# A change to a kernel

A Trainium2 kernel in raw Bass for eight cores. Each change is traced through the code before it is run; then its result is given, and at the end why.

## The inputs

From the reference program:

~~~python
D_MODEL = 1024
BATCH = 8
SEQ = 4096
DEPTH = 1
DEC_BATCH = 128
DEC_SEQ = 8
PAST_LEN = 16384
PAGE_SIZE = 128
MIX_WIDTH = D_MODEL
HG_WIDTH = MIX_WIDTH // 2
HG_EXPAND = 128
HG_HEADS = HG_WIDTH // HG_EXPAND
HG_DK = HG_EXPAND
HG_DV = HG_WIDTH // HG_HEADS
HG_CHUNK = 32
SWA_WIDTH = MIX_WIDTH - HG_WIDTH
SWA_HEAD_DIM = 64
SWA_Q_HEADS = SWA_WIDTH // SWA_HEAD_DIM
SWA_KV_HEADS = 2
SWA_GROUP = SWA_Q_HEADS // SWA_KV_HEADS
WINDOW = 128
SWA_SCALE = SWA_HEAD_DIM ** -0.5
D_FF = 4 * D_MODEL
EPS = 1e-6
IN_SPLITS = (HG_WIDTH, HG_WIDTH, HG_WIDTH, HG_WIDTH,
             SWA_Q_HEADS * SWA_HEAD_DIM, SWA_KV_HEADS * SWA_HEAD_DIM, SWA_KV_HEADS * SWA_HEAD_DIM)
N_IN = sum(IN_SPLITS)
kernel_name = 'hymba_hgrn2_swa_sink_decoder_step'
def setup_inputs(seed: int = 0) -> dict:
    key = jax.random.key(seed)
    ks = jax.random.split(key, 16)
    WB = min(WINDOW, PAST_LEN)
    nrm = jax.random.normal
    f32 = jnp.float32
    return {
        'x_prompt': nrm(ks[0], (BATCH, SEQ, D_MODEL), f32),
        'x_sample': nrm(ks[1], (DEC_BATCH, DEC_SEQ, D_MODEL), f32),
        'state_hgrn': 0.5 * nrm(ks[2], (DEPTH, DEC_BATCH, HG_HEADS, HG_DK, HG_DV), f32),
        'cache_swa_k': nrm(ks[3], (DEPTH, DEC_BATCH, WB, SWA_KV_HEADS, SWA_HEAD_DIM), f32),
        'cache_swa_v': nrm(ks[4], (DEPTH, DEC_BATCH, WB, SWA_KV_HEADS, SWA_HEAD_DIM), f32),
        'ln_mix': 1.0 + 0.02 * nrm(ks[5], (DEPTH, D_MODEL), f32),
        'w_in': nrm(ks[6], (DEPTH, D_MODEL, N_IN), f32) * D_MODEL ** -0.5,
        'lb_logits': 0.1 * nrm(ks[7], (DEPTH + 1, HG_HEADS * HG_DK), f32),
        'hg_norm': 1.0 + 0.02 * nrm(ks[8], (DEPTH, HG_DV), f32),
        'sinks': nrm(ks[9], (DEPTH, SWA_Q_HEADS), f32),
        'w_out': nrm(ks[10], (DEPTH, MIX_WIDTH, D_MODEL), f32) * MIX_WIDTH ** -0.5,
        'ln_mlp': 1.0 + 0.02 * nrm(ks[11], (DEPTH, D_MODEL), f32),
        'w_up': nrm(ks[12], (DEPTH, D_MODEL, D_FF), f32) * D_MODEL ** -0.5,
        'w_down': nrm(ks[13], (DEPTH, D_FF, D_MODEL), f32) * D_FF ** -0.5,
        'ln_final': 1.0 + 0.02 * nrm(ks[14], (D_MODEL,), f32),
    }
~~~

## The kernel

This version passes the check below. Parts that the changes do not touch are left out, as marked.

~~~python
import numpy as np
import concourse.bass as bass
import concourse.mybir as mybir
from concourse.bass_utils import run_bass_kernel_spmd
F32 = mybir.dt.float32
BF16 = mybir.dt.bfloat16
U32 = mybir.dt.uint32
AF = mybir.ActivationFunctionType
ALU = mybir.AluOpType
AXX = mybir.AxisListType.X
NCORES = 8
D = 1024
NT = 32
G = 4
NG = NT // G
SMP = NG
NCH = 24
EPS = 1e-6
NST = 6
NXB = 4
NS0 = 6
NEG = -1.0e30
ZQ, ZG, ZF, ZS, ZV, ZK, WO, WU, WD = 0, 1, 2, 3, 4, 5, 6, 8, 16
FRONT_SLOTS = (0, 1)
MLP_SLOTS = (2, 3, 4, 5)
FIRST_SLOT = {ZF: 5, ZQ: 0, ZG: 1, ZS: 2, ZK: 3, ZV: 4, WO: 6, WO + 1: 7}
LATE_STORE = (WU + 2, WU + 3, WD + 1, WD + 4, WU + 5, WU + 7, WD + 3, WD + 6)
BY_COLUMN = (ZQ, ZG, ZF, ZS) + tuple(range(WU, WD))
class Signal:
    def __init__(self, nc, name, known):
        self.sem = nc.alloc_semaphore(name)
        self.known = known.setdefault(name, {})
        self.n = 0
    def tick(self, key, by=1):
        self.n += by
        self.known[key] = self.n
        return self.sem, by
    def __call__(self, key):
        return self.sem, self.known.get(key, 1)
class Eng:
    def __init__(self, h):
        self.h = h
        self.seen = {}
    def wait_ge(self, sem, v):
        if self.seen.get(sem.name, 0) < v:
            self.h.wait_ge(sem, v)
            self.seen[sem.name] = v
class NS:
    pass
def merge(dense, others):
    out, t, i = [], 0.0, 0
    others = sorted(others, key=lambda o: o[1])
    for s, w in dense:
        while i < len(others) and others[i][1] <= t:
            out.append(others[i][0])
            i += 1
        out.append(s)
        t += w
    return out + [s for s, _ in others[i:]]
def spread(steps, a, b):
    n = max(1, len(steps) - 1)
    return [(s, a + (b - a) * i / n) for i, s in enumerate(steps)]
def attention_steps(g):
    out = []
    for j in range(G + 2):
        p, pp = j - 1, j - 2
        now, before = j < G, 0 <= p < G
        if now:
            out += [("h1", g, j), ("s1", g, j, 0)]
        if before:
            out.append(("s3", g, p, 1))
        if now:
            out.append(("e1", g, j, 0))
        if 0 <= pp < G:
            out.append(("n2T", g, pp))
        if now:
            out += [("s2", g, j, 0), ("s1", g, j, 1)]
        if before:
            out.append(("s4", g, p))
        if now:
            out += [("h2", g, j), ("e1", g, j, 1), ("s3", g, j, 0)]
        if before:
            out += [("out", g, p, 0), ("out", g, p, 1)]
        if now:
            out.append(("h3", g, j))
        if before:
            out.append(("n2", g, p))
        if now:
            out += [("s2", g, j, 1), ("h3b", g, j)]
    return out
def inproj_steps(g):
    nt = 1 if g == SMP else G
    w = 0.45 if g == SMP else 1.73
    a = [((k, g, h), w) for k in ("f", "q", "gg") for h in range(4)]
    b = [(("sq", g, h), w) for h in range(4)] + [(("k", g), w)]
    b += [(("vs", g, j), 0.45) for j in range(nt)] + [(("v", g, j), 1.73) for j in range(nt)]
    return a, b
def gate_steps(g):
    out = []
    for h in range(4):
        out += [("ga", g, h), ("gb", g, h)]
    return out
def mlp_steps(g):
    out = []
    for half in range(2):
        for c in range(4):
            out += [(("up", g, half * 16 + c * 4 + i), 1.73) for i in range(4)]
            if g == NG - 1:
                out += [(("up", SMP, half * 16 + d * 4 + i), 0.45) for d in ([], [0], [1], [2, 3])[c] for i in range(4)]
        for nh in range(2):
            tiles = [(g, j) for j in range(G)] + ([(SMP, 0)] if g == NG - 1 else [])
            out += [(("dn", q, half, nh, j), 3.46) for q, j in tiles]
    return out
def with_fins(steps):
    out, due = [], []
    for s in steps:
# ... lines 117 to 128 left out
    return out
def sample_steps():
    g = SMP
    soft = [("ss1", g, 0), ("se1", g, 0), ("ss2", g, 0), ("ss1", g, 1), ("ssr", g, 0), ("se1", g, 1), ("ss3", g, 0),
            ("ss2", g, 1), ("ssr", g, 1), ("ss3", g, 1)]
    out = [("sct", g, 0), ("sct", g, 1), ("h1", g, 0), ("h2", g, 0)]
    seqs = []
    for q in range(16):
        seqs += [("sqa", g, q), ("sqb", g, q)]
    k = 0
    for s in seqs:
        out.append(s)
        if s[0] == "sqb" and s[2] % 3 and k < len(soft):
            out.append(soft[k])
            k += 1
    return out + soft[k:]
def whole_order():
    order = []
    a, b = inproj_steps(0)
    for j in range(G):
        order.append(("n1", 0, j))
        if j:
            order.append(("n1T", 0, j - 1))
    order.append(("n1T", 0, G - 1))
    order += [s for s, _ in a]
    order += merge(b, spread(gate_steps(0), 2.0, 15.0) + spread([("n1", 1, j) for j in range(G)], 3.0, 12.0))
    a, b = inproj_steps(1)
    norms = [(("n1T", 1, j), 0.6) for j in range(G)]
    first = merge(norms + b + a, spread(attention_steps(0), 0.3, 34.0) + spread(gate_steps(1), 30.0, 38.0))
    order += first
    for g in range(NG):
        other = []
        for j in range(G):
            if g > 0 and g + 2 < NG:
                other.append((("xs", g + 2, j), 5.3))
            if g + 2 < NG:
                other.append((("n1", g + 2, j), 18.0 + 9 * j))
                other.append((("xr", g + 1, j), 20.0 + 9 * j))
                other.append((("n1T", g + 2, j), 22.0 + 9 * j))
            elif g == NG - 2:
                other.append((("xr", g + 1, j), 2.0))
        if g + 2 < NG:
            a, b = inproj_steps(g + 2)
            other += spread(attention_steps(g + 1), 3.0 if g else 9.0, 80.0)
            other += spread([s for s, _ in a], 84.0, 96.0) + spread([s for s, _ in b], 96.5, 108.0)
            other += spread(gate_steps(g + 2), 97.0, 109.0)
        elif g == NG - 2:
            a, b = inproj_steps(SMP)
            other += [(("n1", SMP, 0), 20.0), (("n1T", SMP, 0), 26.0)]
            other += spread(attention_steps(g + 1), 0.5, 56.0)
            other += spread([s for s, _ in a], 58.0, 70.0) + spread([s for s, _ in b], 71.0, 77.0)
            other += spread(gate_steps(SMP), 71.0, 77.0) + spread(sample_steps(), 78.0, 109.5)
        else:
            other += [(("h3s", SMP, 0), 0.5), (("h3", SMP, 0), 2.0), (("h3b", SMP, 0), 4.0), (("out", SMP, 0, 0), 6.0),
                      (("out", SMP, 0, 1), 6.0), (("n2", SMP, 0), 8.0), (("n2T", SMP, 0), 11.5)]
        order += merge(mlp_steps(g), other)
    return with_fins(order)
DENSE = ("f", "q", "gg", "sq", "v", "k", "vs", "out", "up", "dn")
ACT_EVICTS = ("f", "q", "gg", "sq", "v", "k", "up")
INPROJ = ("f", "q", "gg", "sq", "v", "k", "vs")
def chunks_of(s):
    k = s[0]
    if k == "dn":
        return [WD + s[3] * 4 + s[2] * 2, WD + s[3] * 4 + s[2] * 2 + 1]
    return [{"f": ZF, "q": ZQ, "gg": ZG, "sq": ZS, "v": ZV, "k": ZK, "vs": ZK, "out": WO, "up": WU}[k]
            + (s[3] if k == "out" else s[2] // 4 if k == "up" else 0)]
def use_of(s, cid):
    g = s[1]
    if s[0] in INPROJ and g == 1:
        g = 0
    if s[0] in ("up", "dn") and g == SMP:
        g = NG - 1
    return g, cid
def build_program(known):
    nc = bass.Bass("TRN2", target_bir_lowering=False, dynamic_dma_scratch_size=4096)
    order = whole_order()
    def sig(name):
        return Signal(nc, name, known)
    dense = [s for s in order if s[0] in DENSE]
    dpos = {s: i for i, s in enumerate(dense)}
    inproj_last = {s[1]: s for s in dense if s[0] in INPROJ}
    norms = [s for s in order if s[0] in ("n1", "fina")]
# ... lines 211 to 215 left out
    at = {s: i for i, s in enumerate(order)}
    assert len(at) == len(order)
    uses, first_of, last_of = [], {}, {}
    for s in dense:
        for c in chunks_of(s):
            u = use_of(s, c)
            if u not in first_of:
                first_of[u] = s
                uses.append(u)
            last_of[u] = s
    slot_of, before, held = {}, {}, {}
    nf = nm = 0
    for u in uses:
        if u[1] < 8 and u[0] == 0:
            sl = FIRST_SLOT[u[1]]
        elif u[1] < 8:
            sl, nf = FRONT_SLOTS[nf % 2], nf + 1
        else:
            sl, nm = MLP_SLOTS[nm % 4], nm + 1
        slot_of[u], before[u] = sl, held.get(sl)
        held[sl] = u
    nth = {}
    stored, cast = {}, set()
    for u in uses:
        i = nth[u[1]] = nth.get(u[1], -1) + 1
# ... lines 241 to 255 left out
    def xslot(g, j):
        return 8 if g == SMP else (g % 2) * 4 + j
    def sslot(g, j):
        return 8 if g == SMP else ((g + 1) % 2) * 4 + j
    def width(g):
        return 128 if g == SMP else 512
    def tiles_of(g):
        return 1 if g == SMP else G
    def din(name, shape):
        return nc.dram_tensor(name, list(shape), F32, kind="ExternalInput").ap()
    def dout(name, shape):
        return nc.dram_tensor(name, list(shape), F32, kind="ExternalOutput").ap()
# ... lines 268 to 287 left out
    wbf_d = nc.dram_tensor("wbf", [NCH, 128, 4096], BF16).ap()
    def sb(name, shape, dt):
        return nc.alloc_sbuf_tensor("s_" + name, [128] + list(shape), dt)[:]
# ... lines 291 to 304 left out
    sink8 = sb("sink8", [10], F32)
    dl, lb, oml, homl, nhoml, bfm, lnho = (sb(n, [4], F32) for n in ("dl", "lb", "oml", "homl", "nhoml", "bfm", "lnho"))
    XR = nc.alloc_sbuf_tensor("XR", [128, 9 * 2048], BF16)
# ... lines 308 to 312 left out
    xnT_t = nc.alloc_sbuf_tensor("xnT", [128, 4096], BF16)
    hnT = [sb("hnT%d" % i, [8, 512], BF16) for i in range(2)]
# ... lines 315 to 317 left out
    vS = [sb("vS%d" % i, [130], BF16) for i in range(9)]
# ... lines 319 to 321 left out
    aT_t = nc.alloc_sbuf_tensor("aT", [128, 20 * 512], BF16)
    wring = [nc.alloc_sbuf_tensor("wr%d" % i, [128, 4096], BF16)[:] for i in range(6)]
# ... lines 324 to 327 left out
    sg_t = nc.alloc_sbuf_tensor("sg4", [128, 2048], F32)
# ... lines 329 to 336 left out
    P = sb("P", [4, 130], BF16)
    PTp, PTc, O_n = (sb(n, [512], BF16) for n in ("PTp", "PTc", "O_n"))
    U = nc.alloc_sbuf_tensor("U", [128, 20 * 512], BF16)
    def view(t, off, shape):
        ap = t[:, off:off + int(np.prod(shape))]
        if len(shape) == 2:
            ap = ap.rearrange("p (a b) -> p a b", a=shape[0])
        return ap
    def group_buffers(t, TB):
        B = NS()
        B.qtT, B.ktT, B.sgT, B.qsT = (view(t, i * 4 * TB, [4, TB]) for i in range(4))
        B.v_tok = view(t, 16 * TB, [TB // 128, 512])
        return B
# ... lines 350 to 358 left out
    def buf(g):
        return Bs if g == SMP else B0 if g == 0 else B1
    def sg4(g, h):
        TB = width(g)
        return sg_t[:, h * TB:(h + 1) * TB]
    def xnT(g):
        return view(xnT_t, 0, [8, width(g)])
    def hT(g):
        return hnTs if g == SMP else hnT[g % 2]
    def aT(g):
        return view(aT_t, 8192, [16, 128]) if g == SMP else view(aT_t, 0, [16, 512])
    def om_of(g, j):
        return omT[0] if g == SMP else omT[j % 2]
    def pb(i, n=512):
        return nc.alloc_psum_tensor("pb%d" % i, [128, n], F32)[:]
    bank = [pb(i) for i in range(4)]
    OB = bank[3]
    SC = pb(4, 1024)
    Sv = SC.rearrange("p (a b) -> p a b", a=4)
# ... lines 378 to 391 left out
        elif k in ("s2", "ss2"):
            shorts.append(("PT",) + r)
        elif k in ("s3", "ss3"):
# ... lines 395 to 400 left out
    def sbank(u):
        return short[spos[u] % 2]
    def dbank(s):
        return bank[dpos[s] % 3]
    pe_dense, act_dense, dve_dense = sig("pe_dense"), sig("act_dense"), sig("dve_dense")
    pe_short, act_short, dve_short = sig("pe_short"), sig("act_short"), sig("dve_short")
# ... lines 407 to 419 left out
    pool_const, dve_const, act_const, ones_ok = sig("pool_const"), sig("dve_const"), sig("act_const"), sig("ones_ok")
# ... lines 421 to 432 left out
    def dense_evicted(s):
        return act_dense(s) if s[0] in ACT_EVICTS else dve_dense(s)
    def short_evicted(u):
        if u[0] == "P" and u[1] != SMP:
            return st_ok(u[1:])
        return act_short(u) if u[0] in ("T", "M", "OT", "sct") or u[:2] == ("PT", SMP) else dve_short(u)
    def tile_before(g, j):
        return (g, j - 1) if j else (g - 1, G - 1) if g else None
    def halves(g, j):
        return [(g, j, 0), (g, j, 1)]
    softs = [s[1:] for s in order if s[0] in ("s1", "ss1")]
    softpos = {s: i for i, s in enumerate(softs)}
    def soft_before(u):
        i = softpos[u]
        return softs[i - 1] if i else None
    hs4 = [slice(h * 128, (h + 1) * 128) for h in range(4)]
    def bc(ap, n):
        return ap.unsqueeze(2).to_broadcast([128, ap.shape[1], n])
    def bm(ap, a):
        return ap.unsqueeze(1).to_broadcast([128, a, ap.shape[1]])
    def v4(ap):
        return ap.rearrange("p (a b) -> p a b", a=4)
    def owner_before(g):
        return None if g < 2 else g - 1
    def free_group(e, g):
        p = owner_before(g)
        if p is not None:
            e.wait_ge(*pe_S((p, G - 1, 1)))
            e.wait_ge(*pe_O((p, G - 1)))
            e.wait_ge(*pe_short(("P", p, G - 1)))
            e.wait_ge(*om_hg((p, G - 1)))
    def free_om(e, g, j):
        n = g * G + j
        if g == SMP:
            e.wait_ge(*pe_dense(("out", NG - 1, G - 1, 1)))
        elif n >= 2:
            e.wait_ge(*pe_dense(("out", (n - 2) // G, (n - 2) % G, 1)))
    def pe_program():
        e = Eng(nc.tensor)
        mm, tr = nc.tensor.matmul, nc.tensor.transpose
        e.wait_ge(*pool_const("ident"))
        def take_dense(s):
            if dpos[s] >= 3:
                e.wait_ge(*dense_evicted(dense[dpos[s] - 3]))
            return dbank(s)
        def weights(s, cid, part=None):
            u = use_of(s, cid)
            sl = slot_of[u]
            if u in cast:
                e.wait_ge(*c_in[sl][0](u))
                if part != 0:
                    e.wait_ge(*c_in[sl][1](u))
            else:
                e.wait_ge(*w_in[sl](u))
            W = wring[sl]
            if cid == ZK:
                return W[:, 0:2048].rearrange("p (k c) -> p k c", k=8)
            if cid in BY_COLUMN:
                return W.rearrange("p (h k c) -> p h k c", h=4, k=8)
            return W.rearrange("p (k c) -> p k c", k=8)
        def take_short(u):
            if spos[u] >= 2:
                e.wait_ge(*short_evicted(shorts[spos[u] - 2]))
            return sbank(u)
        def by_feature(s, src, h):
            TB = width(s[1])
            bk = take_dense(s)
            W = weights(s, chunks_of(s)[0], h // 2)
            for k in range(8):
                ins = mm(bk[:, 0:TB], lhsT=W[:, h, k, :], rhs=src[:, k, :], start=k == 0, stop=k == 7)
            ins.then_inc(*pe_dense.tick(s))
        def by_token(s, j, W, cols):
            bk = take_dense(s)
            src = xnT(s[1])
            for k in range(8):
                ins = mm(bk[:, 0:cols.stop - cols.start], lhsT=src[:, k, j * 128:(j + 1) * 128], rhs=W[:, k, cols],
                         start=k == 0, stop=k == 7)
            ins.then_inc(*pe_dense.tick(s))
        for s in order:
            k, g = s[0], s[1]
            B, TB = buf(g), width(g)
# ... lines 514 to 519 left out
                    ins = tr(bkb[:, c * 128:(c + 1) * 128], xb[:, c * 128:(c + 1) * 128], ident)
                ins.then_inc(*pe_short.tick(s))
            elif k in ("f", "q", "gg", "sq"):
                e.wait_ge(*dve_short(("n1T", g, tiles_of(g) - 1)))
                by_feature(s, xnT(g), s[2])
            elif k == "k":
                bk = take_dense(s)
                W = weights(s, ZK)
                src = xnT(g)
                for c in range(8):
                    ins = mm(bk[:, 0:TB], lhsT=W[:, c, 0:128], rhs=src[:, c, :], start=c == 0, stop=c == 7)
                ins.then_inc(*pe_dense.tick(s))
            elif k == "v":
                by_token(s, s[2], weights(s, ZV), slice(0, 512))
# ... lines 534 to 536 left out
            elif k == "s1":
# ... lines 538 to 541 left out
                if not (g or j):
                    e.wait_ge(*dve_const(("neg", hf)))
                e.wait_ge(*act_dense(("k", g)))
                e.wait_ge(*act_dense(("sq", g, 3)))
                kT = kTr[g % 2]
                k0 = j * 128 if g or j else (j + 1) * 128
# ... lines 548 to 554 left out
            elif k in ("s2", "ss2"):
                u = ("PT",) + s[1:]
                bkb = take_short(u).bitcast(BF16)
                e.wait_ge(*(p_ok(s[1:]) if k == "s2" else pn_ok(s[1:])))
                for i in range(4):
                    ins = tr(bkb[:, hs4[i]], P[:, i, 0:128], ident)
# ... lines 561 to 631 left out
            elif k == "out":
                j = s[2]
                bk = take_dense(s)
                W = weights(s, chunks_of(s)[0])
# ... lines 636 to 642 left out
                e.wait_ge(*dve_short(("n2T", g, tiles_of(g) - 1)))
                by_feature(s, hT(g), s[2] % 4)
            elif k == "dn":
                half, nh, j = s[2], s[3], s[4]
                bk = take_dense(s)
                for r, cid in enumerate(chunks_of(s)):
                    W = weights(s, cid)
# ... lines 650 to 713 left out
        def square(src, sums, s):
            if squares:
                e.wait_ge(*squares[-1])
            tick = ssq2_ok if s[0] == "n2" else ssq_ok
            act(out=junk, in_=src, func=AF.Square, accum_out=sums).then_inc(*tick.tick(s))
            squares.append(tick(s))
        def norm_stats(s, src, ready):
            i = npos[s]
            ssq, tv, rs = stat[i % NST]
            e.wait_ge(*ready)
            if i >= NST:
                p = norms[i - NST]
                e.wait_ge(*(fin_ok(p) if p[0] == "fina" else dve_normed(p)))
            square(src, ssq[:, 0:1], s)
            e.wait_ge(*ssq_ok(s))
            act(out=tv, in_=ssq, func=AF.Ln, scale=1.0 / D, bias=epsc[:, 0:1]).then_inc(*tv_ok.tick(s))
            e.wait_ge(*tv_ok(s))
            act(out=rs, in_=tv, func=AF.Exp, scale=-0.5).then_inc(*rs_ok.tick(s))
# ... lines 732 to 878 left out
    def dve_program():
# ... lines 880 to 882 left out
        def first_constants():
            e.wait_ge(*small_in("all"))
            tt(out=dl, in0=lbl[:, 0:4], in1=lbl[:, 4:8], op=ALU.subtract).then_inc(*dve_const.tick("dl"))
            v.tensor_scalar(out=sink8, in0=sink, scalar1=8.0, scalar2=None, op0=ALU.mult).then_inc(*dve_const.tick("sink8"))
            for i in range(9):
                v.memset(vS[i], 1.0).then_inc(*dve_const.tick(("vS", i)))
            v.memset(Sv[:, :, 0:128], NEG).then_inc(*dve_const.tick(("neg", 0)))
        def gate_constants():
            e.wait_ge(*act_const("lb"))
            v.tensor_scalar(out=oml, in0=lb, scalar1=1.0, scalar2=None, op0=ALU.add).then_inc(*dve_const.tick("e1"))
            e.wait_ge(*dve_const("e1"))
            v.reciprocal(out=lb, in_=oml).then_inc(*dve_const.tick("lb"))
            e.wait_ge(*dve_const("lb"))
            v.tensor_scalar(out=oml, in0=lb, scalar1=-0.5, scalar2=0.5, op0=ALU.mult, op1=ALU.add).then_inc(*dve_const.tick("ho"))
            e.wait_ge(*dve_const("ho"))
            v.tensor_scalar(out=homl, in0=oml, scalar1=1.0e-30, scalar2=None, op0=ALU.max).then_inc(*dve_const.tick("homl"))
            v.tensor_scalar(out=nhoml, in0=oml, scalar1=-1.0, scalar2=None, op0=ALU.mult).then_inc(*dve_const.tick("nhoml"))
            tt(out=bfm, in0=lb, in1=oml, op=ALU.add).then_inc(*dve_const.tick("all"))
        def scaled_rows(s):
            i = xpos[s]
            xs = xres[sslot(s[1], s[2])]
            e.wait_ge(*lnmix_in("in"))
            e.wait_ge(*rs_ok(s))
            if i >= NXB:
                p = xnbs[i - NXB]
                e.wait_ge(*pe_short((p[0] + "T",) + p[1:]))
            stt(out=xnb[i % NXB], in0=xs, scalar=stat[npos[s] % NST][2][:, 0:1], in1=lnmix, op0=ALU.mult,
                op1=ALU.mult).then_inc(*dve_normed.tick(s))
        def softmax_front(u, view4, sk):
            p = soft_before(u)
            e.wait_ge(*cp_ok(u))
            v.tensor_reduce(out=mx, in_=view4, axis=AXX, op=ALU.max).then_inc(*mx_ok.tick(u))
            e.wait_ge(*mx_ok(u))
            tt(out=mxs, in0=mx, in1=sk, op=ALU.max).then_inc(*mxs_ok.tick(u))
            e.wait_ge(*mxs_ok(u))
            if p is not None:
                e.wait_ge(*p_ok(p))
            tt(out=diff[:, :, 128:129], in0=sk.unsqueeze(2), in1=mxs.unsqueeze(2), op=ALU.subtract)
            tt(out=diff[:, :, 0:128], in0=view4, in1=bc(mxs, 128), op=ALU.subtract).then_inc(*diff_ok.tick(u))
        def sequence_keys(q):
            e.wait_ge(*act_short(("T", SMP, 0)))
            if q >= 2:
                e.wait_ge(*pe_short(("P", SMP, q - 2)))
            else:
                e.wait_ge(*om_hg((NG - 1, G - 1)))
            v.tensor_scalar(out=Bs.ktm[q % 2], in0=kt_tok, scalar1=seqmask[:, q:q + 1], scalar2=None,
                            op0=ALU.mult).then_inc(*ktm_ok.tick(q))
        for s in order:
            k, g = s[0], s[1]
            B, TB, nt = buf(g), width(g), tiles_of(g)
            if s == ("f", 0, 0):
                first_constants()
            elif s == ("f", 0, 2):
                gate_constants()
            elif s == ("up", 0, 12):
                e.wait_ge(*pool_const("mnt"))
                v.tensor_reduce(out=mnew, in_=mnt.rearrange("p (s j) -> p j s", j=8), axis=AXX,
                                op=ALU.max).then_inc(*dve_const.tick("mnew"))
            if k == "n1":
                scaled_rows(s)
# ... lines 943 to 951 left out
            elif k in ("n1T", "n2T"):
                j = s[2]
                e.wait_ge(*pe_short(s))
                if k == "n1T":
                    dst = xnT(g)
                    if g:
                        e.wait_ge(*pe_dense(inproj_last[g - 1]))
                else:
                    dst = hT(g)
                    if 2 <= g < SMP:
                        e.wait_ge(*pe_dense(("up", g - 2, 31)))
                v.tensor_copy(out=dst[:, 0:8, j * 128:(j + 1) * 128],
                              in_=sbank(s).bitcast(BF16).rearrange("p (a b) -> p a b", a=8)).then_inc(*dve_short.tick(s))
                if k == "n2T":
                    c = 8 if g == SMP else xslot(g, j)
                    e.wait_ge(*ssq2_ok(("n2", g, j)))
                    if 2 <= g < SMP:
                        e.wait_ge(*dve_dense(("dn", g - 2, 1, 1, j)))
# ... lines 970 to 986 left out
                e.wait_ge(*eb_ok((g, h)))
                e.wait_ge(*act_dense(("q", g, h)))
                tt(out=B.qtT[:, h, :], in0=B.qtT[:, h, :], in1=Eb[:, 0:TB], op=ALU.mult).then_inc(*qt_ok.tick((g, h)))
            elif k == "vs":
                j = s[2]
                dst = vS[8] if g == SMP else vS[(g * G + j) % 8]
                if 2 <= g < SMP:
                    e.wait_ge(*pe_short(("PV", g - 1, 3, 1)))
                if g == SMP or (g == NG - 1 and j == G - 1):
                    e.wait_ge(*kv_ok(g))
                    src = kvout[:, 128:256]
                else:
                    e.wait_ge(*pe_dense(s))
                    src = dbank(s)[:, 0:128]
                v.tensor_copy(out=dst.rearrange("p (a b) -> p a b", a=2)[:, :, 0:64],
                              in_=src.rearrange("p (a b) -> p a b", a=2)).then_inc(*dve_dense.tick(s))
            elif k == "s1":
                u = s[1:]
                e.wait_ge(*pe_S(u))
                e.wait_ge(*pool_const("all"))
                if u[:2] == (0, 0):
                    e.wait_ge(*dve_const(("neg", s[3])))
                v.copy_predicated(out=Sv[:, :, 0:128], mask=bm(mcur.bitcast(U32), 4),
                                  data=Sv[:, :, 128:256]).then_inc(*cp_ok.tick(u))
                softmax_front(u, Sv[:, :, 0:128], sink8[:, 4 * s[3]:4 * s[3] + 4])
                if u == (0, 0, 0):
                    e.wait_ge(*diff_ok(u))
                    v.memset(Sv[:, :, 0:128], NEG).then_inc(*dve_const.tick(("neg", 1)))
            elif k == "s2":
                u = s[1:]
                p = soft_before(u)
# ... lines 1018 to 1027 left out
                tt(out=v4(PTp), in0=pt, in1=bm(maskp, 4), op=ALU.mult)
                tt(out=v4(PTc), in0=pt, in1=bm(maskc, 4), op=ALU.mult).then_inc(*dve_short.tick(("PT",) + u))
            elif k == "s3":
                u = s[1:]
# ... lines 1032 to 1036 left out
                if p is not None:
                    e.wait_ge(*dve_short(("PV",) + p))
                tt(out=den, in0=pv[:, :, 64], in1=es[hf], op=ALU.add).then_inc(*den_ok.tick(u))
                e.wait_ge(*den_ok(u))
# ... lines 1041 to 1096 left out
            elif k == "up":
# ... lines 1098 to 1105 left out
                elif g != SMP:
                    e.wait_ge(*pe_dense(("dn", g - 1, 1, 1, G - 1)))
                r = rl[uppos[s] % 2]
                tt(out=aT(g)[:, fl % 16, :], in0=r[:, 0:TB], in1=r[:, 0:TB], op=ALU.mult).then_inc(*sq_ok.tick((g, fl)))
            elif k == "dn":
# ... lines 1111 to 1113 left out
                if half:
                    e.wait_ge(*dve_dense(("dn", g, 0, nh, j)))
                e.wait_ge(*pe_dense(s))
                c = slice(nh * 512, (nh + 1) * 512)
                stt(out=xres[i][:, c], in0=dbank(s), scalar=rs2[:, i:i + 1], in1=xres[i][:, c], op0=ALU.mult,
# ... lines 1119 to 1128 left out
            elif k == "sqb":
# ... lines 1130 to 1133 left out
                e.wait_ge(*s0b_ok(q))
                tt(out=S0[q % NS0], in0=sbank(u), in1=S0[q % NS0], op=ALU.add).then_inc(*dve_short.tick(u))
            elif k == "ss1":
                u = s[1:]
                e.wait_ge(*pe_S(u))
                e.wait_ge(*dve_const("mnew"))
                sv = v4(SC[:, 0:512])
                v.copy_predicated(out=sv[:, :, 0:8], mask=bm(mnew.bitcast(U32), 4),
                                  data=SC[:, 512:544].rearrange("p (a b) -> p a b", a=4)).then_inc(*cp_ok.tick(u))
                softmax_front(u, sv, sink8[:, 8 + s[2]:9 + s[2]].to_broadcast([128, 4]))
            elif k == "se1":
                u = s[1:]
                e.wait_ge(*p_ok(u))
                v.tensor_reduce(out=den, in_=P[:, :, 0:129], axis=AXX, op=ALU.add).then_inc(*den_ok.tick(u))
                e.wait_ge(*den_ok(u))
                v.reciprocal(out=rden, in_=den).then_inc(*rden_ok.tick(u))
# ... lines 1150 to 1160 left out
            elif k == "ssr":
# ... lines 1162 to 1165 left out
                tt(out=PTn.rearrange("p (s g i) -> p s g i", s=16, g=4),
                   in0=sbank(("R",) + u).rearrange("p (s g i) -> p s g i", s=16, g=4),
                   in1=swm.unsqueeze(2).to_broadcast([128, 16, 4, 8]), op=ALU.mult).then_inc(*dve_short.tick(("R",) + u))
            elif k == "ss3":
                kv = s[2]
# ... lines 1171 to 1174 left out
                v.tensor_copy(out=om_of(g, 0)[rows, 4:8, :].rearrange("p g (s i) -> p s g i", i=8),
                              in_=sbank(u)[rows, :].rearrange("p (s g i) -> p s g i", s=16, g=4)).then_inc(*dve_short.tick(u))
    def pool_program():
        e = Eng(nc.gpsimd)
        p = nc.gpsimd
        GE, SEL = ALU.is_ge, p.affine_select
        def build(ap, name, *cuts, value=1.0):
            p.memset(ap, value).then_inc(*pool_const.tick((name, 0)))
            for i, (pat, base, cm, op, fill) in enumerate(cuts):
                e.wait_ge(*pool_const((name, i)))
                SEL(out=ap, in_=ap, pattern=pat, base=base, channel_multiplier=cm, compare_op=op,
                    fill=fill).then_inc(*pool_const.tick(name if i + 1 == len(cuts) else (name, i + 1)))
        def cast_load(u):
            cid, sl = u[1], slot_of[u]
            b = before[u]
            if b is not None:
                e.wait_ge(*pe_dense(last_of[b]))
                if stored[b[1]] == b:
                    e.wait_ge(*w_out[sl](b))
            n = 1024 if cid == ZK else 2048
            for h in range(2):
                p.dma_start(out=wring[sl][:, h * n:(h + 1) * n],
                            in_=wall_d[cid][:, h * n:(h + 1) * n]).then_inc(*c_in[sl][h].tick(u, 16))
# ... lines 1198 to 1211 left out
        def sample_constants():
            build(seqmask, "seqmask", ([[-8, 16]], 0, 1, GE, 0.0), ([[8, 16]], 7, -1, GE, 0.0))
            build(swm, "swm", ([[8, 16], [1, 8]], 0, -1, GE, 0.0), ([[-8, 16], [0, 8]], 0, 1, GE, 0.0))
            build(mold, "mold", ([[-1, 8]], -1, 1, GE, 0.0))
        def new_masks():
            build(mnt, "mnt", ([[-8, 16], [-1, 8]], 0, 1, GE, 0.0), ([[8, 16], [0, 8]], 7, -1, GE, 0.0))
            build(rsel, "rsel", ([[0, 16], [-1, 8]], 0, 1, ALU.not_equal, 1.0), value=0.0)
        def state_rows(q):
            e.wait_ge(*s0_in[q % NS0](q))
            if q >= 2:
                e.wait_ge(*pe_O((SMP, "q", q - 2)))
            p.tensor_copy(out=Bs.S0b[q % 2], in_=S0[q % NS0]).then_inc(*s0b_ok.tick(q))
        for s in order:
            k, g = s[0], s[1]
            B, TB = buf(g), width(g)
# ... lines 1227 to 1248 left out
            elif k == "h3b":
                j = s[2]
                e.wait_ge(*t1_ok((g, j)))
                for h in range(4):
                    e.wait_ge(*act_dense(("gg", g, h)))
                free_om(e, g, j)
                cs = slice(0, 128) if g == SMP else slice(j * 128, (j + 1) * 128)
# ... lines 1256 to 1261 left out
            elif k == "sqb":
                q = s[2]
                for h in range(4):
                    e.wait_ge(*dec_ok((g, h)))
                e.wait_ge(*dve_short(("P", g, q)))
                d = decs.rearrange("p (h s) -> p h s", h=4)[:, :, q]
                p.tensor_tensor(out=v4(S0[q % NS0]), in0=v4(S0[q % NS0]), in1=bc(d, 128),
                                op=ALU.mult).then_inc(*snew_ok.tick(q))
            if s == ("f", SMP, 0):
                free_group(e, SMP)
                for i in range(4):
                    sl = slice(4 * i, 4 * i + 4)
                    p.dma_start(out=Bs.ckb[:, sl, :], in_=ck_d[sl].rearrange("s k c -> k s c")).then_inc(*ck_in[i].tick("in", 16))
                for i in range(4):
                    sl = slice(4 * i, 4 * i + 4)
                    p.dma_start(out=Bs.cvb[:, sl, :], in_=cv_d[sl].rearrange("s k c -> k s c")).then_inc(*cv_in[i].tick("in", 16))
    def sp_program():
        e = Eng(nc.sync)
        dma = nc.sync.dma_start
        def stage_x(g, j):
            i = sslot(g, j)
            if g >= 3:
                e.wait_ge(*y_out[i]((g - 3, j)))
            elif g == 2:
                e.wait_ge(*pe_dense(("out", 0, G - 1, 1)))
                e.wait_ge(*w_out[6]((0, WO)))
                e.wait_ge(*w_out[7]((0, WO + 1)))
            n = g * G + j
            dma(out=xres[i], in_=x_d[n * 128:(n + 1) * 128, :]).then_inc(*x_in[i].tick(("s", g, j), 16))
        def residual_x(g, j):
            i = xslot(g, j)
            if g + 1 < NG:
                e.wait_ge(*dve_normed(("n1", g + 1, j)))
            else:
                e.wait_ge(*y_out[i]((g - 2, j)))
            n = g * G + j
            dma(out=xres[i], in_=x_d[n * 128:(n + 1) * 128, :]).then_inc(*x_in[i].tick(("r", g, j), 16))
        def load_w(u):
            cid, sl = u[1], slot_of[u]
            b = before[u]
            if b is not None:
                e.wait_ge(*pe_dense(last_of[b]))
                if stored[b[1]] == b:
                    e.wait_ge(*w_out[sl](b))
            f = stored[cid]
            e.wait_ge(*w_out[slot_of[f]](f))
            n = 2048 if cid == ZK else 4096
            dma(out=wring[sl][:, 0:n], in_=wbf_d[cid][:, 0:n]).then_inc(*w_in[sl].tick(u, 16))
        def store_w(u):
            cid, sl = u[1], slot_of[u]
            e.wait_ge(*c_in[sl][0](u))
            e.wait_ge(*c_in[sl][1](u))
            n = 2048 if cid == ZK else 4096
            dma(out=wbf_d[cid][:, 0:n], in_=wring[sl][:, 0:n]).then_inc(*w_out[sl].tick(u, 16))
# ... lines 1316 to 1371 left out
    def load_state(e, dma, q):
        i = q % NS0
        if q >= NS0:
            e.wait_ge(*ss_out[i](q - NS0))
        else:
            for h in range(4):
                e.wait_ge(*kt_ok((NG - 1, h)))
            e.wait_ge(*pe_dense(inproj_last[NG - 1]))
        dma(out=S0[i].rearrange("p (h v) -> p h v", h=4),
            in_=st_d[q].rearrange("h d v -> d h v")).then_inc(*s0_in[i].tick(q, 16))
# ... lines 1382 to 1387 left out
def _by_row(a):
    return np.ascontiguousarray(a.reshape(8, 128, a.shape[1]).transpose(1, 0, 2)).reshape(128, -1)
def _by_column(a):
    return np.ascontiguousarray(a.reshape(8, 128, 4, 128).transpose(1, 2, 0, 3)).reshape(128, -1)
def _build_wall(w_in, w_out, w_up, w_down):
    zq, zf, zi, zg = w_in[:, 0:512], w_in[:, 512:1024], w_in[:, 1024:1536], w_in[:, 1536:2048]
    sq, sk, sv = w_in[:, 2048:2560], w_in[:, 2560:2688], w_in[:, 2688:2816]
# ... lines 1395 to 1436 left out
def kernel(x_prompt, x_sample, state_hgrn, cache_swa_k, cache_swa_v, ln_mix, w_in, lb_logits, hg_norm, sinks,
# ... lines 1438 to 1444 left out
    R = res.results
# ... lines 1446 to 1452 left out
    vs = np.concatenate([R[c]["vs"].reshape(16, 128, 2, 64) for c in range(NCORES)], axis=0)[None]
# ... lines 1454 to 1456 left out
~~~

## The check

Each version is built for the chip and then run in the instruction-level simulator with its race detector on. The run must end, and the outputs must be finite and agree with the reference within bounds. A version can fail by a data race, a semaphore race, a deadlock, NaN or inf, wrong values, a read of memory that it has not written, or a refusal by the build. The simulator fills memory that was never written with NaN and refuses most reads of bytes that still belong to an earlier tile. The race detector takes semaphore waits and drains, with what follows from them, as order. Queue order serves between TensorE's matmuls and transposes, except in the row-tile case below; on another engine it does not order a compute instruction's write after an earlier compute instruction's read, whatever the distance. It also counts as data races, when nothing orders them, two engines on one PSUM bank and 32-partition quadrant, reads included; two matmuls from different row tiles of one tiling mode into one bank and quadrant; and two Pool instructions in which different Q7 cores both read or both write the same 16 partitions, the cores being counted from each operand's start partition. A wait on an engine's compute instruction covers its earlier compute instructions. Most reads of SBUF or PSUM bytes last written under another tensor's name are refused, padding included.

## Change 1, to the kernel above

~~~diff
--- before.py
+++ after.py
@@ -23,7 +23,7 @@
 ZQ, ZG, ZF, ZS, ZV, ZK, WO, WU, WD = 0, 1, 2, 3, 4, 5, 6, 8, 16
 FRONT_SLOTS = (0, 1)
 MLP_SLOTS = (2, 3, 4, 5)
-FIRST_SLOT = {ZF: 5, ZQ: 0, ZG: 1, ZS: 2, ZK: 3, ZV: 4, WO: 6, WO + 1: 7}
+FIRST_SLOT = {ZF: 5, ZQ: 0, ZG: 1, ZS: 4, ZK: 3, ZV: 2, WO: 6, WO + 1: 7}
 LATE_STORE = (WU + 2, WU + 3, WD + 1, WD + 4, WU + 5, WU + 7, WD + 3, WD + 6)
 BY_COLUMN = (ZQ, ZG, ZF, ZS) + tuple(range(WU, WD))
 class Signal:
@@ -60,41 +60,28 @@
 def spread(steps, a, b):
     n = max(1, len(steps) - 1)
     return [(s, a + (b - a) * i / n) for i, s in enumerate(steps)]
-def attention_steps(g):
+LINEAR = (("h1", 0.0), ("h2", 3.5), ("h3", 6.9), ("h3b", 8.7))
+SOFTMAX = (("s1", 0, 0.1), ("m1", 0, 1.75), ("e1", 0, 3.5), ("s2", 0, 5.2), ("s1", 1, 5.3), ("m1", 1, 7.0), ("s3", 0, 8.6),
+           ("e1", 1, 8.7), ("s2", 1, 10.4), ("s3", 1, 13.9), ("s4", 15.7))
+CLOSING = (("out", 0, 19.0), ("out", 1, 19.0), ("n2", 20.8), ("n2T", 24.2))
+def tile_steps(table, g, j, t, scale=1.0):
+    return [((r[0], g, j) + r[1:-1], t + scale * r[-1]) for r in table]
+def attention_steps(g, t, pitch):
     out = []
-    for j in range(G + 2):
-        p, pp = j - 1, j - 2
-        now, before = j < G, 0 <= p < G
-        if now:
-            out += [("h1", g, j), ("s1", g, j, 0)]
-        if before:
-            out.append(("s3", g, p, 1))
-        if now:
-            out.append(("e1", g, j, 0))
-        if 0 <= pp < G:
-            out.append(("n2T", g, pp))
-        if now:
-            out += [("s2", g, j, 0), ("s1", g, j, 1)]
-        if before:
-            out.append(("s4", g, p))
-        if now:
-            out += [("h2", g, j), ("e1", g, j, 1), ("s3", g, j, 0)]
-        if before:
-            out += [("out", g, p, 0), ("out", g, p, 1)]
-        if now:
-            out.append(("h3", g, j))
-        if before:
-            out.append(("n2", g, p))
-        if now:
-            out += [("s2", g, j, 1), ("h3b", g, j)]
+    for j in range(G):
+        for table in (LINEAR, SOFTMAX, CLOSING):
+            out += tile_steps(table, g, j, t + j * pitch)
     return out
 def inproj_steps(g):
     nt = 1 if g == SMP else G
     w = 0.45 if g == SMP else 1.73
-    a = [((k, g, h), w) for k in ("f", "q", "gg") for h in range(4)]
-    b = [(("sq", g, h), w) for h in range(4)] + [(("k", g), w)]
-    b += [(("vs", g, j), 0.45) for j in range(nt)] + [(("v", g, j), 1.73) for j in range(nt)]
-    return a, b
+    p = {k: [((k, g, h), w) for h in range(4)] for k in ("f", "q", "gg", "sq")}
+    p["k"] = [(("k", g), w)]
+    p["vs"] = [(("vs", g, j), 0.45) for j in range(nt)]
+    p["v"] = [(("v", g, j), 1.73) for j in range(nt)]
+    return p
+def timed(steps, a, b):
+    return spread([s for s, _ in steps], a, b)
 def gate_steps(g):
     out = []
     for h in range(4):
@@ -144,18 +131,24 @@
     return out + soft[k:]
 def whole_order():
     order = []
-    a, b = inproj_steps(0)
+    p = inproj_steps(0)
     for j in range(G):
         order.append(("n1", 0, j))
         if j:
             order.append(("n1T", 0, j - 1))
     order.append(("n1T", 0, G - 1))
-    order += [s for s, _ in a]
-    order += merge(b, spread(gate_steps(0), 2.0, 15.0) + spread([("n1", 1, j) for j in range(G)], 3.0, 12.0))
-    a, b = inproj_steps(1)
-    norms = [(("n1T", 1, j), 0.6) for j in range(G)]
-    first = merge(norms + b + a, spread(attention_steps(0), 0.3, 34.0) + spread(gate_steps(1), 30.0, 38.0))
-    order += first
+    dense = p["sq"] + p["k"] + p["vs"] + p["f"] + p["q"] + p["v"] + p["gg"]
+    other = spread([("n1", 1, j) for j in range(G)], 12.0, 21.0) + spread(gate_steps(0), 26.0, 42.0)
+    p = inproj_steps(1)
+    t = sum(w for _, w in dense)
+    for j in range(G):
+        dense += [(("n1T", 1, j), 0.6)] + p["vs"][j:j + 1] + p["v"][j:j + 1]
+        other += tile_steps(SOFTMAX, 0, j, 11.0 + 9.5 * j, 0.85)
+        other += tile_steps(LINEAR, 0, j, t + 6.5 + 7.5 * j, 0.9)
+        other += tile_steps(CLOSING, 0, j, t + 7.5 * j - 1.0)
+    dense += p["k"] + p["sq"] + p["f"] + p["q"] + p["gg"]
+    other += spread(gate_steps(1), t + 32.0, t + 40.0)
+    order += merge(dense, other)
     for g in range(NG):
         other = []
         for j in range(G):
@@ -168,16 +161,19 @@
             elif g == NG - 2:
                 other.append((("xr", g + 1, j), 2.0))
         if g + 2 < NG:
-            a, b = inproj_steps(g + 2)
-            other += spread(attention_steps(g + 1), 3.0 if g else 9.0, 80.0)
-            other += spread([s for s, _ in a], 84.0, 96.0) + spread([s for s, _ in b], 96.5, 108.0)
-            other += spread(gate_steps(g + 2), 97.0, 109.0)
+            p = inproj_steps(g + 2)
+            other += attention_steps(g + 1, 3.0 if g else 8.0, 19.5 if g else 18.5)
+            other += timed(p["f"], 66.0, 71.0) + timed(p["q"] + p["gg"], 73.0, 86.0)
+            other += timed(p["sq"] + p["k"] + p["vs"] + p["v"], 88.0, 108.0)
+            other += spread(gate_steps(g + 2), 88.0, 108.0)
         elif g == NG - 2:
-            a, b = inproj_steps(SMP)
-            other += [(("n1", SMP, 0), 20.0), (("n1T", SMP, 0), 26.0)]
-            other += spread(attention_steps(g + 1), 0.5, 56.0)
-            other += spread([s for s, _ in a], 58.0, 70.0) + spread([s for s, _ in b], 71.0, 77.0)
-            other += spread(gate_steps(SMP), 71.0, 77.0) + spread(sample_steps(), 78.0, 109.5)
+            p = inproj_steps(SMP)
+            other += [(("n1", SMP, 0), 3.0), (("n1T", SMP, 0), 9.0)]
+            other += timed(p["f"], 12.0, 15.0) + timed(p["k"] + p["vs"], 20.0, 21.0)
+            other += attention_steps(g + 1, 1.0, 12.5)
+            other += timed(p["q"], 48.5, 51.0) + timed(p["gg"], 52.0, 54.0) + timed(p["sq"], 60.0, 62.0)
+            other += timed(p["v"], 65.0, 65.0)
+            other += spread(gate_steps(SMP), 52.5, 64.0) + spread(sample_steps(), 67.0, 109.5)
         else:
             other += [(("h3s", SMP, 0), 0.5), (("h3", SMP, 0), 2.0), (("h3b", SMP, 0), 4.0), (("out", SMP, 0, 0), 6.0),
                       (("out", SMP, 0, 1), 6.0), (("n2", SMP, 0), 8.0), (("n2T", SMP, 0), 11.5)]
@@ -368,6 +364,8 @@
     def aT(g):
         return view(aT_t, 8192, [16, 128]) if g == SMP else view(aT_t, 0, [16, 512])
     def om_of(g, j):
+        if g == 0:
+            return hnT[1][:, :, j * 128:(j + 1) * 128]
         return omT[0] if g == SMP else omT[j % 2]
     def pb(i, n=512):
         return nc.alloc_psum_tensor("pb%d" % i, [128, n], F32)[:]
@@ -465,7 +463,7 @@
         n = g * G + j
         if g == SMP:
             e.wait_ge(*pe_dense(("out", NG - 1, G - 1, 1)))
-        elif n >= 2:
+        elif n >= G + 2:
             e.wait_ge(*pe_dense(("out", (n - 2) // G, (n - 2) % G, 1)))
     def pe_program():
         e = Eng(nc.tensor)
@@ -502,6 +500,7 @@
                 ins = mm(bk[:, 0:TB], lhsT=W[:, h, k, :], rhs=src[:, k, :], start=k == 0, stop=k == 7)
             ins.then_inc(*pe_dense.tick(s))
         def by_token(s, j, W, cols):
+            e.wait_ge(*dve_short(("n1T", s[1], j)))
             bk = take_dense(s)
             src = xnT(s[1])
             for k in range(8):
@@ -523,6 +522,7 @@
                 e.wait_ge(*dve_short(("n1T", g, tiles_of(g) - 1)))
                 by_feature(s, xnT(g), s[2])
             elif k == "k":
+                e.wait_ge(*dve_short(("n1T", g, tiles_of(g) - 1)))
                 bk = take_dense(s)
                 W = weights(s, ZK)
                 src = xnT(g)
@@ -908,10 +908,11 @@
                 e.wait_ge(*pe_short((p[0] + "T",) + p[1:]))
             stt(out=xnb[i % NXB], in0=xs, scalar=stat[npos[s] % NST][2][:, 0:1], in1=lnmix, op0=ALU.mult,
                 op1=ALU.mult).then_inc(*dve_normed.tick(s))
-        def softmax_front(u, view4, sk):
-            p = soft_before(u)
+        def softmax_maximum(u, view4):
             e.wait_ge(*cp_ok(u))
             v.tensor_reduce(out=mx, in_=view4, axis=AXX, op=ALU.max).then_inc(*mx_ok.tick(u))
+        def softmax_shift(u, view4, sk):
+            p = soft_before(u)
             e.wait_ge(*mx_ok(u))
             tt(out=mxs, in0=mx, in1=sk, op=ALU.max).then_inc(*mxs_ok.tick(u))
             e.wait_ge(*mxs_ok(u))
@@ -958,7 +959,9 @@
                         e.wait_ge(*pe_dense(inproj_last[g - 1]))
                 else:
                     dst = hT(g)
-                    if 2 <= g < SMP:
+                    if g == 1:
+                        e.wait_ge(*pe_dense(("out", 0, G - 1, 1)))
+                    elif 2 <= g < SMP:
                         e.wait_ge(*pe_dense(("up", g - 2, 31)))
                 v.tensor_copy(out=dst[:, 0:8, j * 128:(j + 1) * 128],
                               in_=sbank(s).bitcast(BF16).rearrange("p (a b) -> p a b", a=8)).then_inc(*dve_short.tick(s))
@@ -1008,7 +1011,10 @@
                     e.wait_ge(*dve_const(("neg", s[3])))
                 v.copy_predicated(out=Sv[:, :, 0:128], mask=bm(mcur.bitcast(U32), 4),
                                   data=Sv[:, :, 128:256]).then_inc(*cp_ok.tick(u))
-                softmax_front(u, Sv[:, :, 0:128], sink8[:, 4 * s[3]:4 * s[3] + 4])
+                softmax_maximum(u, Sv[:, :, 0:128])
+            elif k == "m1":
+                u = s[1:]
+                softmax_shift(u, Sv[:, :, 0:128], sink8[:, 4 * s[3]:4 * s[3] + 4])
                 if u == (0, 0, 0):
                     e.wait_ge(*diff_ok(u))
                     v.memset(Sv[:, :, 0:128], NEG).then_inc(*dve_const.tick(("neg", 1)))
@@ -1140,7 +1146,8 @@
                 sv = v4(SC[:, 0:512])
                 v.copy_predicated(out=sv[:, :, 0:8], mask=bm(mnew.bitcast(U32), 4),
                                   data=SC[:, 512:544].rearrange("p (a b) -> p a b", a=4)).then_inc(*cp_ok.tick(u))
-                softmax_front(u, sv, sink8[:, 8 + s[2]:9 + s[2]].to_broadcast([128, 4]))
+                softmax_maximum(u, sv)
+                softmax_shift(u, sv, sink8[:, 8 + s[2]:9 + s[2]].to_broadcast([128, 4]))
             elif k == "se1":
                 u = s[1:]
                 e.wait_ge(*p_ok(u))
@@ -1267,7 +1274,7 @@
                 d = decs.rearrange("p (h s) -> p h s", h=4)[:, :, q]
                 p.tensor_tensor(out=v4(S0[q % NS0]), in0=v4(S0[q % NS0]), in1=bc(d, 128),
                                 op=ALU.mult).then_inc(*snew_ok.tick(q))
-            if s == ("f", SMP, 0):
+            if s == ("q", SMP, 0):
                 free_group(e, SMP)
                 for i in range(4):
                     sl = slice(4 * i, 4 * i + 4)
~~~

### Trace

1. Hunks in order.
- FIRST_SLOT swaps ZS (2→4) and ZV (4→2) in `wring`.
- `attention_steps` becomes timed tables with a new step `m1`; `inproj_steps` returns a dict.
- `whole_order` reorders group 0 (sq, k, vs before f), interleaves group 1, and retimes later groups.
- `om_of(0, j)` moves to 128-column slices of `hnT[1]`; `free_om` starts at n >= 6.
- `by_token` and `k` on TensorE gain waits on `n1T`.
- `softmax_front` splits into maximum (s1) and shift (m1).
- `n2T` of group 1 waits for `("out", 0, 3, 1)`.
- The `ck`/`cv` loads move from `("f", SMP, 0)` to `("q", SMP, 0)`.

2. `om_of`. Could `hnT[1]` be overwritten while group 0 uses it? The printed other name for it is `hT(g)` for odd g, first written by `n2T` of group 1. That now executes `e.wait_ge(*pe_dense(("out", 0, G - 1, 1)))`, which covers every earlier TensorE read of the slices. Slices j = 0..3 are columns 0, 128, 256 and 384, so they are disjoint. Shape is [128, 8, 128], enough for rows 4:8 of the SWA part. Closed for the printed accesses; the writer of the OT half is left out.

3. `free_om`. Group 1 has n = 4..7. n = 4 and 5 are the first users of `omT[0]` and `omT[1]`, since group 0 no longer uses them. n = 6 waits for `out(1,0)` and n = 7 for `out(1,1)`. A middle case, n = 18, waits for tile 16. SMP waits for `out(7,3)`. Correct.

4. The softmax split. Can a second s1 overwrite `mx` before m1 reads it? In SOFTMAX, s1/0 is at 0.1, m1/0 at 1.75, s1/1 at 5.3 and m1/1 at 7.0. In group 0, with scale 0.85 and pitch 9.5, the next tile's s1/0 comes 9.585 after the tile's start, and its m1/1 at 5.95. So every m1 precedes the next s1. m1 waits `mx_ok(u)` then `mxs_ok(u)`, so the next reduce is ordered after the read of `mx`. The `("neg", 1)` memset sits in m1 of (0,0,0), ahead of s1/1 on DVE, and TensorE's s1/1 waits for it. Closed.

5. TensorE's new waits. `n1T(1,j)` now precedes `vs(1,j)` and `v(1,j)` pairwise, so waiting on tile j suffices for `by_token`, which reads only columns j*128 to (j+1)*128. `k`, which reads all TB columns, waits on the last tile. On DVE, `n1T(1,j)` waits for `inproj_last[0]`, which is gg(0,3), earlier on TensorE. No cycle there.

6. Group 0's new order against the one-time DVE constants. `dense = p["sq"] + p["k"] + p["vs"] + p["f"] + ...` puts `vs(0,0..3)` before `f(0,0)`. DVE calls `first_constants()` only at `s == ("f", 0, 0)`. That routine runs `v.memset(vS[i], 1.0)` for i = 0..8, the whole [130] columns. `vs(0,j)` copies V into `vS[j]`, j = 0..3, columns 0:64 of each 65. So the memsets come after the copies and set group 0's values to 1.0. The old order had f first. If the run finishes, the values are finite and wrong.

7. Is step 6 also a race? `vS[0]` is ordered: TensorE's `vs(0,3)` waits for eviction of the dense step three earlier, `vs(0,0)`, and DVE waits for `vs(0,3)`. For `vS[1..3]` no printed wait that covers the copy lies between copy and memset; about five DVE instructions do. Both are writes on one engine, and the stated check excludes queue order for a write after a read, but does not spell out this write-after-write. A race report is possible, not certain. TensorE's PV reads come after the memsets through s1's and s2's DVE results.

8. First-group weight slots. Slots 2..5 now hold ZV, ZK, ZS, ZF; the first four MLP chunks replace them in that order. v(1,3) is last for ZV, and ZK, ZS, ZF end later in group 1's projection, all before `up(0,0)`. Waits in `before` point to earlier TensorE steps. The order in which Pool issues cast loads is left out. No fault shown.

9. Front slots after group 0. `slot_of` alternates `FRONT_SLOTS[nf % 2]` over uses with u[1] < 8 and group >= 1. In the g = 0 trip, `attention_steps(1, 8.0, 18.5)` places `out(1,j)` at 8 + 18.5j + 19 = 27, 45.5, 64 and 82.5. The projection of group 2 has `timed(p["f"], 66.0, 71.0)`.
- nf = 0: (1, WO) → slot 0, at 27.
- nf = 1: (1, WO+1) → slot 1.
- nf = 2: (2, ZF) → slot 0, at 66, with `before` = (1, WO).
`last_of[(1, WO)]` is `("out", 1, 3, 0)`, at 82.5.

10. Does anything let ZF load earlier? (2, ZF) is not ZF's first use; either loader printed, `load_w` or `cast_load`, begins with `e.wait_ge(*pe_dense(last_of[b]))`. So the load waits for `out(1,3,0)`. TensorE walks `order`: at `f(2,0)` it calls `weights`, which waits for that very load before its matmuls. `merge` sorts others by time, so `out(1,3,0)` stands after `f(2,0)` on the same TensorE stream. TensorE cannot reach the instruction whose tick frees the slot: a closed cycle. In the old order attention ended by 80 and f began at 84, so out was complete.

11. Is it only that trip? For middle g, out(g+1,3) is at 3 + 58.5 + 19 = 80.5 and f(g+2) is again at 66, with WO and WO+1 filling both front slots. In the g = 6 trip, f(SMP) and k come at 12 and 20, then WO and WO+1 take the two slots; q(SMP) at 48.5 needs slot of WO, last read at `out(7,3,0)`, 1 + 37.5 + 19 = 57.5. The same cycle recurs.

12. `ck`/`cv` at q(SMP). `free_group` there waits on group 7's last s3/PV-type results, and Pool reaches it in its own stream. q at 48.5 precedes tile (7,3)'s attention end, but `owner_before(8)` is 7, so Pool would wait at q(SMP) for `pe_O((7,3))` and `om_hg((7,3))`. `om_hg` belongs to attention work of tile (7,3): LINEAR starts at 1 + 37.5 = 38.5 and h3b is at 47.2, before 48.5. The softmax side needs no printed Pool work after that. No cycle shown.

13. Weighing. Two faults are found. The V overwrite of step 6 shows only in the output comparison, or possibly as a write-write race on `vS[1..3]`. The cycle of steps 9 and 10 is certain on every schedule: TensorE stops at `f(2,0)` and no output is ever compared. The forecast is a deadlock met first, with a race report on `vS` as the main alternative.

Verdict before the run: it deadlocks (chance of passing: 3 in 100).

### Result

The version failed with a data race.

~~~text
RaceCondition: Single-core race (core 0)
WRITE(s_vS1) without proper synchronization with prior op WRITE(s_vS1) which is DVE instruction #10, but this WRITE is only synchronized with DVE instructions through #9.
Prior Instruction I-14225 : DVE TensorCopy out=[dt.bfloat16@s_vS1_set:[[130, 128], [65, 2], [1, 64]]] in=[dt.float32@pb0_set:[[512, 128], [1, 128]]]  update:S[dve_dense]++1
Current Instruction I-14234 : DVE Memset out=[dt.bfloat16@s_vS1_set:[[130, 128], [1, 130]]] mode=Const constant=16256  update:S[dve_const]++1
~~~

## Trying a fix

Steps 6 and 7 found this: DVE #10 is the `vs(0,1)` copy, I-14234 the late `s_vS1` memset. Memsets must precede copies, with a `dve_const` wait. Steps 9 to 11 need projections after `out`; `out(7,0,1)` at 20 also blocks `vs(SMP)` at 21.

~~~diff
--- before.py
+++ after.py
@@ -164,15 +164,14 @@
             p = inproj_steps(g + 2)
             other += attention_steps(g + 1, 3.0 if g else 8.0, 19.5 if g else 18.5)
-            other += timed(p["f"], 66.0, 71.0) + timed(p["q"] + p["gg"], 73.0, 86.0)
-            other += timed(p["sq"] + p["k"] + p["vs"] + p["v"], 88.0, 108.0)
-            other += spread(gate_steps(g + 2), 88.0, 108.0)
+            other += timed(p["f"] + p["q"] + p["gg"], 84.0, 96.0)
+            other += timed(p["sq"] + p["k"] + p["vs"] + p["v"], 96.5, 108.0)
+            other += spread(gate_steps(g + 2), 97.0, 109.0)
         elif g == NG - 2:
             p = inproj_steps(SMP)
             other += [(("n1", SMP, 0), 3.0), (("n1T", SMP, 0), 9.0)]
-            other += timed(p["f"], 12.0, 15.0) + timed(p["k"] + p["vs"], 20.0, 21.0)
             other += attention_steps(g + 1, 1.0, 12.5)
-            other += timed(p["q"], 48.5, 51.0) + timed(p["gg"], 52.0, 54.0) + timed(p["sq"], 60.0, 62.0)
-            other += timed(p["v"], 65.0, 65.0)
-            other += spread(gate_steps(SMP), 52.5, 64.0) + spread(sample_steps(), 67.0, 109.5)
+            other += timed(p["f"] + p["q"] + p["gg"], 58.0, 70.0)
+            other += timed(p["sq"] + p["k"] + p["vs"] + p["v"], 71.0, 77.0)
+            other += spread(gate_steps(SMP), 71.0, 77.0) + spread(sample_steps(), 78.0, 109.5)
         else:
             other += [(("h3s", SMP, 0), 0.5), (("h3", SMP, 0), 2.0), (("h3b", SMP, 0), 4.0), (("out", SMP, 0, 0), 6.0),
@@ -932,5 +931,5 @@
             k, g = s[0], s[1]
             B, TB, nt = buf(g), width(g), tiles_of(g)
-            if s == ("f", 0, 0):
+            if s == ("sq", 0, 0):
                 first_constants()
             elif s == ("f", 0, 2):
@@ -994,4 +993,5 @@
                 j = s[2]
                 dst = vS[8] if g == SMP else vS[(g * G + j) % 8]
+                e.wait_ge(*dve_const(("vS", 8 if g == SMP else (g * G + j) % 8)))
                 if 2 <= g < SMP:
                     e.wait_ge(*pe_short(("PV", g - 1, 3, 1)))
~~~

The memsets now stand before every V copy, and each copy waits for its own memset. The last `out` steps stand at 82.5, 80.5 and 57.5, before projections at 84 and 58, so two front slots suffice. The timed attention, `m1` and the new first group remain. Their left-out ScalarE and Pool accesses, chiefly in group 0, may hide another race or cycle; that is the main risk. Chance of passing: 58 in 100.

The patched version passed the check.

The run confirms the whole patch; no hunk ran alone, and it was not run on a chip. Moving `first_constants()` and waiting on `dve_const` cure the race. Placing projections after `out` gives up the change's early `f` and its overlap with attention, in the `SMP` trip too, where `f` at 12 was not shown faulty. Choosing slots where `FRONT_SLOTS[nf % 2]` stands is another place to mend the cycle.

## Why change 1 failed

The deciding rule is the check's: waits and drains, with what follows from them, make order, and between compute instructions queue order serves only TensorE's matmuls and transposes, except in the row-tile case. Queue order therefore orders no two DVE writes.

A chip would be harmed: on `vS[0]`, where the order is established, the memset replaces V by 1.0 (not run).

The earlier kernel had f first, and `e.wait_ge(*dve_const("e1"))` in `gate_constants` ordered the memsets before the copies.

For the slots, a load waits for the last reader of the chunk it replaces, so that reader must precede the new chunk's first use in `order`. The earlier times, attention ending at 80 before f at 84, kept this.

The trace in hindsight. Step 7 found the pair and the coverage up to `vs(0,0)`, yet called a race report "possible, not certain" because write-after-write is not spelled out. The check names only waits, drains and TensorE queue order as order, so the unprotected `vS[1]` pair sufficed. Step 13 then ranked the cycle first without comparing times: the memset stands in group 0's projection, and the stop at `f(2,0)` comes in the MLP of group 0, after group 1's projection.

The cycle of steps 9 and 10 follows from the printed code, but no run showed it. The patched version does not have it, since its projections follow the last `out`.

Step 11 overlooked an earlier cycle at g = 6, the one that the try names: `out(7,0,1)` at 20 needs WO+1 in the slot of ZK, whose last reader is `vs(SMP,0)` at 21. Step 12 misnamed the waits of `free_group`, which include `pe_S((p, G - 1, 1))`.

To carry over. When a reordering moves a buffer's first writers ahead of the step that triggers its one-time initialisation, check both the program order and that a semaphore wait or a drain, or what follows from one, orders the two writes. Under this check, queue order on DVE does not stand in for it.
